# A change to a kernel

A Trainium2 kernel in Tile. Each change is traced through the code before it is run; then its result is given, and at the end why.

## The inputs

From the reference program:

~~~python
D_MODEL = 1024
BATCH = 1
SEQ = 256
DEPTH = 2
DEC_BATCH = 8
DEC_SEQ = 8
PAST_LEN = 256
PAGE_SIZE = 128
D_MIX = D_MODEL
HEAD_DIM = 64
D_ATT = (3 * D_MIX) // 8
D_REC = (3 * D_MIX) // 8
D_CONV = D_MIX - D_ATT - D_REC
N_HEADS_ATT = D_ATT // HEAD_DIM
N_HEADS_REC = D_REC // HEAD_DIM
DILATED_BRANCHES = ((128, 1), (512, 4), (2048, 16))
WIN_MAX = max(w for w, _ in DILATED_BRANCHES)
ROPE_THETA = 10000.0
CONV_WIDTH = 3
D_FF = -(-8 * D_MODEL // (3 * 256)) * 256
D_IN_PROJ = 3 * D_ATT + 4 * D_REC + 3 * D_CONV
Q_BLOCK = 128
REC_CHUNK = 64
NORM_EPS = 1e-6
kernel_name = 'hymba_dilated_hgrn2_shortconv_step'
_drawn_inputs = setup_inputs
def setup_inputs(seed: int = 0) -> dict:
    key = jax.random.key(seed)
    ks = jax.random.split(key, 20)
    wbuf = min(WIN_MAX, PAST_LEN)
    f32 = jnp.float32
    nrm = lambda k, s: jax.random.normal(k, s, f32)
    return {
        'x_prompt': nrm(ks[0], (BATCH, SEQ, D_MODEL)),
        'x_sample': nrm(ks[1], (DEC_BATCH, DEC_SEQ, D_MODEL)),
        'cache_k': nrm(ks[2], (DEPTH, DEC_BATCH, wbuf, N_HEADS_ATT, HEAD_DIM)),
        'cache_v': nrm(ks[3], (DEPTH, DEC_BATCH, wbuf, N_HEADS_ATT, HEAD_DIM)),
        'state_hgrn': 0.5 * nrm(ks[4], (DEPTH, DEC_BATCH, N_HEADS_REC, HEAD_DIM, HEAD_DIM)),
        'state_conv': nrm(ks[5], (DEPTH, DEC_BATCH, CONV_WIDTH - 1, D_CONV)),
        'c_prompt': nrm(ks[6], (BATCH, D_MODEL)),
        'c_sample': nrm(ks[7], (DEC_BATCH, D_MODEL)),
        'w_ada': 0.5 * D_MODEL ** -0.5 * nrm(ks[8], (DEPTH, D_MODEL, 6 * D_MODEL)),
        'b_ada': 0.01 * nrm(ks[9], (DEPTH, 6 * D_MODEL)),
        'w_in': D_MODEL ** -0.5 * nrm(ks[10], (DEPTH, D_MODEL, D_IN_PROJ)),
        'conv_w': CONV_WIDTH ** -0.5 * nrm(ks[11], (DEPTH, CONV_WIDTH, D_CONV)),
        'conv_b': 0.01 * nrm(ks[12], (DEPTH, D_CONV)),
        'hgrn_lb_logits': 0.5 * nrm(ks[13], (DEPTH, D_REC)),
        'hgrn_norm_w': 1.0 + 0.01 * nrm(ks[14], (DEPTH, D_REC)),
        'w_out': D_MIX ** -0.5 * nrm(ks[15], (DEPTH, D_MIX, D_MODEL)),
        'w_ffn_in': D_MODEL ** -0.5 * nrm(ks[16], (DEPTH, D_MODEL, 2 * D_FF)),
        'w_ffn_out': D_FF ** -0.5 * nrm(ks[17], (DEPTH, D_FF, D_MODEL)),
        'final_norm_w': 1.0 + 0.01 * nrm(ks[18], (D_MODEL,)),
    }
def setup_inputs(seed=0):
    import zlib
    import numpy as np
    out = dict(_drawn_inputs(seed))
    spreads = {}
    factors = {}
    for name, (base, spread) in spreads.items():
        noise = np.random.default_rng([zlib.crc32(name.encode()), seed]).standard_normal(out[name].shape)
        drawn = base * np.exp(spread * noise) if base else spread * noise
        out[name] = jnp.asarray(drawn.astype(out[name].dtype))
    for name, factor in factors.items():
        out[name] = (out[name] * factor).astype(out[name].dtype)
    return out
~~~

## The kernel

This version passes the check below. Parts that the changes do not touch are left out, as marked.

~~~python
from contextlib import ExitStack
import numpy as np
import concourse.bass as bass
import concourse.tile as tile
from concourse import mybir
from concourse._compat import with_exitstack
FT = mybir.dt.float32
FR = mybir.dt.float32r
I32 = mybir.dt.int32
AF = mybir.ActivationFunctionType
OP = mybir.AluOpType
AX = mybir.AxisListType
DEPTH, DM, SEQ, NB, DS, PAST = 2, 1024, 256, 8, 8, 256
NS = NB * DS
T = SEQ + NS
KT = DM // 128
HD = 64
DA = 384
DC = 256
NP = 3
# ... lines 21 to 24 left out
LEVELS = 7
RING, WSP = 7, 4
SLOT = 1024
QA, KA, VA, QR, FRG, IR, GR, BC, CC, XC = 0, 3, 6, 9, 12, 15, 18, 21, 23, 25
# ... lines 29 to 39 left out
        for _ in range(n):
# ... lines 41 to 66 left out
def trunk(ctx, tc, A):
# ... lines 68 to 81 left out
    V, S, G, P, D = (Engine(n) for n in ("vector", "scalar", "gpsimd", "tensor", "sync"))
    consts = ctx.enter_context(tc.tile_pool(name="consts", bufs=1))
    ring = ctx.enter_context(tc.tile_pool(name="ring", bufs=RING))
    wsp = ctx.enter_context(tc.tile_pool(name="wsp", bufs=WSP))
    work = ctx.enter_context(tc.tile_pool(name="work", bufs=2))
    psum = ctx.enter_context(tc.tile_pool(name="psum", bufs=1, space=PS))
    def ps_mm():
        return psum.tile([128, 512], FT, name="mm", tag="mm", bufs=3)
    def ps_s(shape):
        return psum.tile(list(shape), FT, name="s", tag="s", bufs=2)
    def bank_s():
        return ps_s([128, 512])
    def ps_t(shape):
        return psum.tile(list(shape), FT, name="t", tag="t", bufs=2)
    def ps_a(shape):
        return psum.tile(list(shape), FT, name="a", tag="a", bufs=1)
    def tmp(n=T):
        t = work.tile([128, T], FT, name="tmp", tag="tmp", bufs=5)
        return t[:, :n]
# ... lines 101 to 132 left out
    def pump():
        while True:
# ... lines 135 to 140 left out
            elif i < len(items) and (i - state["freed"] < RING or items[i] in early_raw):
                src, n = slot(items[i])
# ... lines 143 to 179 left out
        while next_kind() in ("ada", "ada0"):
# ... lines 181 to 189 left out
    sides, off, every, count, done = [], [], [6], [0], [0]
    def put_off(f, wait, fold=False):
        off.append((done[0] + wait, f, fold))
# ... lines 193 to 224 left out
    C = {}
# ... lines 226 to 239 left out
    def ada_step(bank=None):
# ... lines 241 to 247 left out
        ps = ada_ps[0][:, :256]
# ... lines 249 to 255 left out
        bank = ada_ps[0]
# ... lines 257 to 260 left out
        def end(sb):
            fd = fold if kind == "ada" else fold0 if k1 - k0 == 2 else fold1
            n = fd.shape[1]
            pt = bank[:, 256:256 + 2 * n].rearrange("p (j b) -> p j b", b=9)
# ... lines 265 to 279 left out
        while n and next_kind() in ("ada", "ada0"):
# ... lines 281 to 299 left out
        P.matmul(out, whi, xhi, start=start, stop=False)
        P.matmul(out, whi, xlo, start=False, stop=False)
        P.matmul(out, wlo, xhi, start=False, stop=stop)
    def mtile(kind, xs, order=None, bank=None, last=False):
        pieces = cut(take(kind), KT)
        ps = (bank or ps_mm)()
# ... lines 306 to 313 left out
    def mtiles(group, xs, order=None, before=None):
# ... lines 315 to 405 left out
    def hilo(hi, lo, src):
        S.activation(hi, src, AF.Copy)
        V.tensor_tensor(lo, src, hi, op=OP.subtract)
    sums = {}
# ... lines 410 to 422 left out
        S.activation(y, ps, AF.Abs_reciprocal_sqrt, bias=eps, scale=1.0 / width)
# ... lines 424 to 426 left out
        V.scalar_tensor_tensor(y, t, 1.5, y, op0=OP.add, op1=OP.mult)
# ... lines 428 to 452 left out
        def us_scale(self, E, k0, k1, first=False):
# ... lines 454 to 456 left out
        def us_norm(self, E, k0, k1, first=True):
# ... lines 458 to 472 left out
        m.us_scale(G, 0, KT, first=True)
        ps = ps_t([128, T])
# ... lines 475 to 483 left out
        m.us_norm(V, 0, 2, first=False)
# ... lines 485 to 514 left out
    def residual(l, g, m, ps):
        t = work.tile([128, NS], FT, name="rt")
        V.tensor_tensor(seqs(t), seqs(ps[:, SEQ:T]), per_seq(l, g + m), op=OP.mult)
        V.scalar_tensor_tensor(x[:, m, :SEQ], ps[:, :SEQ], mod[l][:, g + m, 0:1], x[:, m, :SEQ],
                               op0=OP.mult, op1=OP.add)
        V.tensor_tensor(x[:, m, SEQ:], x[:, m, SEQ:], t, op=OP.add)
        add_square(m)
    def warm(n, bank=None):
        ps = bank if bank is not None else ps_t([128, 128])
        for _ in range(n):
            P.matmul(ps[:, :128], ones, ones, start=True, stop=True, skip_group_check=True)
    def last_tile(l, m, ps):
        pinned.update(("vector", "scalar", "sync"))
        parts = ((0, SEQ), (SEQ, T))
        sq, t = tmp(), work.tile([128, NS], FT, name="rt")
        rb = work.tile([128, T], FT, name="rstd", bufs=1)
        sum_ps = ps_t([128, T])
        P.matmul(sum_ps, ones, sums["acc"], start=True, stop=False, skip_group_check=True)
        table(AF.Abs_reciprocal_sqrt, x[:, m - 1, 0:1])
        V.scalar_tensor_tensor(x[:, m, :SEQ], ps[:, :SEQ], mod[l][:, 40 + m, 0:1], x[:, m, :SEQ],
                               op0=OP.mult, op1=OP.add)
        V.tensor_tensor(seqs(t), seqs(ps[:, SEQ:T]), per_seq(l, 40 + m), op=OP.mult)
        V.tensor_tensor(x[:, m, SEQ:], x[:, m, SEQ:], t, op=OP.add)
# ... lines 538 to 540 left out
        for a, b in parts:
            S.activation(rb[:, a:b], sum_ps[:, a:b], AF.Abs_reciprocal_sqrt, bias=eps, scale=1.0 / DM)
        S.activation(x[:, m], x[:, m], AF.Copy, scale=fnw[:, m:m + 1])
        def newton(a, b):
            n = tmp()[:, a:b]
            V.scalar_tensor_tensor(n, sum_ps[:, a:b], EPS * DM, rb[:, a:b], op0=OP.add, op1=OP.mult)
            V.scalar_tensor_tensor(n, n, -0.5 / DM, rb[:, a:b], op0=OP.mult, op1=OP.mult)
            V.scalar_tensor_tensor(rb[:, a:b], n, 1.5, rb[:, a:b], op0=OP.add, op1=OP.mult)
        def out(E, name, y, k0, k1, a, b):
            V.tensor_tensor(y[:, k0:k1], x[:, k0:k1, a:b], rb[:, None, a:b].to_broadcast([128, k1 - k0, b - a]),
                            op=OP.mult)
            E.dma_start(A[name][:, k0:k1], y[:, k0:k1])
# ... lines 553 to 560 left out
    def begin():
# ... lines 562 to 567 left out
        S.activation(sil, cT, AF.Silu)
        table(AF.Abs_reciprocal_sqrt, sil[:, 0, 0:1])
        sq = [work.tile([128, T], FT, name="sqacc", bufs=1)] + [tmp() for _ in range(4)]
        sq += [wsp.tile([128, SLOT], FR, name="whi")[:, :T].bitcast(FT) for _ in range(3)]
        for k in range(KT):
            if k in (2, 5, 7):
                V.tensor_tensor(sq[k], x[:, k], x[:, k], op=OP.mult)
            else:
                S.activation(sq[k], x[:, k], AF.Square)
            if k in (3, 7):
                a, b = (0, 1) if k == 3 else (5, 7)
                V.tensor_tensor(sq[a], sq[a], sq[b], op=OP.add)
        sums["sq"] = [sq[k] for k in (2, 0, 3, 4, 6, 5)]
    def begin_sum():
        sums["ps"] = ps_t([128, T])
        for i, sq in enumerate(sums["sq"]):
            P.matmul(sums["ps"], ones, sq, start=i == 0, stop=i == len(sums["sq"]) - 1)
    def begin_rb():
        rb = work.tile([128, T], FT, name="rstd", bufs=1)
        inv_rms(rb, sums["ps"], DM)
        return rb
    late_cols = [("cos", T), ("sin", T), ("Bp", 384), ("Bs", PAST + 32), ("bmask", NB), ("sel", 64),
                 ("convw", DEPTH * 8), ("normw", DEPTH * NP), ("fnw", KT)]
    late = consts.tile([128, sum(n for _, n in late_cols)], FT, name="late")
    masks = consts.tile([128, LEVELS, 64], I32, name="masks")
# ... lines 593 to 596 left out
    normw = C["normw"].rearrange("p (l c) -> p l c", l=DEPTH)
    AT = consts.tile([128, 2, 2 * NP, 128], FT, name="AT")
    G.memset(AT, 0.0)
    ATs = consts.tile([128, NP, 64], FT, name="ATs")
    G.memset(ATs, 0.0)
    Qbd = consts.tile([128, NP, NB, 32], FT, name="Qbd")
    G.memset(Qbd, 0.0)
    lb = consts.tile([128, DEPTH, NP], FT, name="lb")
    lbc = consts.tile([128, DEPTH, NP], FT, name="lbc")
    def lower_bounds():
        mx = consts.tile([128, NP], FT, name="lmx")
        sm = consts.tile([128, 2, NP], FT, name="lsm")
        V.tensor_tensor(mx, logits[:, 0], logits[:, 1], op=OP.max)
        V.tensor_tensor(sm, logits, mx[:, None, :].to_broadcast([128, 2, NP]), op=OP.subtract)
        S.activation(sm, sm, AF.Exp)
        V.tensor_tensor(mx, sm[:, 0], sm[:, 1], op=OP.add)
        V.reciprocal(mx, mx)
        V.tensor_tensor(sm, sm, mx[:, None, :].to_broadcast([128, 2, NP]), op=OP.mult)
        V.tensor_tensor(mx, sm[:, 0], sm[:, 1], op=OP.add)
        V.tensor_tensor(lb[:, 0], sm[:, 0], sm[:, 0], op=OP.subtract)
        V.tensor_tensor(lb[:, 1], mx, sm[:, 0], op=OP.subtract)
        V.tensor_scalar(lbc, lb, -1.0, 1.0, op0=OP.mult, op1=OP.add)
    def heads(hp):
        return slice(64 * hp, 64 * hp + 64)
    def block_diagonal(q):
        for p in range(NP):
# ... lines 623 to 646 stand in the diff
            if len(a.shape) == 2:
                return a.rearrange("q (n two l) -> q n two l", two=2, l=2 ** (i - 1))[:, :, 1]
            return a.rearrange("q c (n two l) -> q c n two l", two=2, l=2 ** (i - 1))[:, :, :, 1]
        def keep(i, E, O, d):
            def put(dst, src):
                c = dst.shape[1]
                m = masks[:, i] if not i else later_half(masks[:, i], i)
                m = m.unsqueeze(1).to_broadcast([128, c] + list(m.shape[1:]))
                if i:
                    src = src.rearrange("q c (n l) -> q c n l", l=2 ** (i - 1))
                V.copy_predicated(later_half(dst, i), m, src)
            if i == 6:
                for par in range(2):
                    first = slice(64 * par, 64 * par + 32)
                    V.tensor_copy(AT[first, 0, :, 32:64], E[first])
                    S.activation(AT[first, 1, :, 32:64], O[first], AF.Copy)
                return
            put(AT[:, 0, :, 0:64], E)
            put(AT[:, 1, :, 0:64], O)
# ... lines 666 to 672 stand in the diff
                    P.matmul(ps[32 * j:32 * j + 32, u, :], Qbd[:, u // 2, b, :], s0[:, u // 2, b, :],
                             start=True, stop=True)
            so = mp.tile([128, 2 * NP, 64], FT, name="so", bufs=1)
            S.activation(so, ps, AF.Copy)
            return so
        def sample_outputs(so):
            d = ps_t([128, NP, NS])
            for p in range(NP):
                for hp in range(2):
                    P.matmul(d[heads(hp), p, :], ivs[heads(hp), p, :], ATs[heads(hp), p, :], start=p == 0, stop=False,
                             skip_group_check=True)
            for p in range(NP):
                for g in range(2):
                    for hp in range(2):
                        P.matmul(d[heads(hp), p, 32 * g:32 * g + 32], so[:, 2 * p + g, :], sel[:, hp, :], start=False,
# ... lines 688 to 694 stand in the diff
            for hp in range(2):
                S.activation(KTs[heads(hp)], pt[:, :, 64 * hp:64 * hp + 64], AF.Copy)
            return KTs
        def sample_values(p, F8):
            Vx = mp.tile([128, NB, 64], FT, name="Vx", tag="F2", bufs=1)
            G.tensor_tensor(Vx, ivs[:, p, None, :].to_broadcast([128, NB, 64]),
                            bmask[:, :, None].to_broadcast([128, NB, 64]), op=OP.mult)
            G.tensor_tensor(s0[:, p], s0[:, p], F8[:, p, SEQ // 8:, None].to_broadcast([128, NB, 64]), op=OP.mult)
            return Vx
        def sample_state(p, Vx, KTs):
            pS = [ps_s([128, 4, 64]) for _ in range(2)]
            for hp in range(2):
                for g in range(2):
                    t = slice(64 * hp + 32 * g, 64 * hp + 32 * g + 32)
                    P.matmul(pS[g][heads(hp)].rearrange("p b d -> p (b d)"), KTs[t, p, :],
                             Vx[t, 4 * g:4 * g + 4].rearrange("p b d -> p (b d)"), start=True, stop=True)
# ... lines 711 to 746 stand in the diff
                                Fh[:, :, :, 0, None].to_broadcast([128, NP, n, L]), op=OP.mult)
                S.activation(halves(Qn)[:, :, :, 0], halves(Q)[:, :, :, 0], AF.Copy)
            Kn = mp.tile([128, NP, W], FT, name=f"K{2 * L}", tag="Kr", bufs=2)
            V.tensor_tensor(halves(Kn)[:, :, :, 0], halves(K)[:, :, :, 0],
                            Fh[:, :, :, 1, None].to_broadcast([128, NP, n, L]), op=OP.mult)
            S.activation(halves(Kn)[:, :, :, 1], halves(K)[:, :, :, 1], AF.Copy)
# ... lines 753 to 788 stand in the diff
            S.activation(osq[:, :, c:c + n], d, AF.Square)
        S.activation(osq[:, :, SEQ:], o[:, :, SEQ:], AF.Square)
        d = ps_t([128, NP, 128])
        for p in range(NP):
            for hp in range(2):
                c = 128 * p + 64 * hp
                P.matmul(d[heads(hp), p, :], iv[:, 0, c:c + 64], AT[:, hp, p, :], start=True, stop=True)
        out(d, 0, 128)
        d = ps_t([128, NP, 128])
        for p in range(NP):
            for hp in range(2):
                c = 128 * p + 64 * hp
                P.matmul(d[heads(hp), p, :], iv[:, 1, c:c + 64], AT[:, hp, NP + p, :], start=True, stop=False)
            for hp in range(2):
                c = 128 * p + 64 * hp
                P.matmul(d[heads(hp), p, :], iv[:, 0, c:c + 64], cross[:, hp, p, :], start=False, stop=True)
        out(d, 128, 128)
        sample_state(0, Vx, KTs)
        Vx = sample_values(1, F8)
        yield
        KTp = mp.tile([128, 2, NP, 128], FT, name="KTp", tag="Kr", bufs=2)
        for j in range(2):
            pt = ps_t([128, NP, 128])
            for p in range(NP):
                P.transpose(pt[:, p, :], K[:, p, 128 * j:128 * j + 128], ident)
            S.activation(KTp[:, j], pt, AF.Copy)
        sample_state(1, Vx, KTs)
        Vx = sample_values(2, F8)
        yield
        def norm_head(p):
            ps = ps_t([128, T])
            P.matmul(ps, bones, osq[:, p], start=True, stop=True)
            inv_rms(osq[:, p], ps, HD)
            G.tensor_tensor(o[:, p], o[:, p], osq[:, p], op=OP.mult)
        norm_head(0)
        norm_head(1)
        pS = ps_s([128, NP, 64])
        for p in range(NP):
            for j in range(2):
                for hp in range(2):
                    c = 128 * p + 64 * hp
                    P.matmul(pS[heads(hp), p, :], KTp[:, j, p, 64 * hp:64 * hp + 64], iv[:, j, c:c + 64],
                             start=j == 0, stop=j == 1)
        hs = mp.tile([128, NP, 64], FT, name="hs", bufs=1)
        S.activation(hs, pS, AF.Copy)
        G.dma_start(A["o_hp"][l], hs)
        sample_state(2, Vx, KTs)
        norm_head(2)
        done()
    def rope(dst, ps):
        rot = tmp()
        for a, b, s in ((0, 32, -1.0), (32, 0, 1.0), (64, 96, -1.0), (96, 64, 1.0)):
            S.activation(rot[a:a + 32, :], ps[b:b + 32, :T], AF.Copy, scale=s)
        V.tensor_tensor(dst, ps[:, :T], cos, op=OP.mult)
        G.tensor_tensor(rot, rot, sin, op=OP.mult)
        V.tensor_tensor(dst, dst, rot, op=OP.add)
    def softmax(mp, sc, ps, bias, parts):
        n = parts[-1][1]
        V.scalar_tensor_tensor(sc[:, :n], ps[:, :n], HD ** -0.5, bias, op0=OP.mult, op1=OP.add)
        st = mp.tile([128, 3, 2], FT, name="smst", bufs=2)
        for i, (a, b) in enumerate(parts):
            V.tensor_reduce(st[:, 0, i:i + 1], sc[:, a:b], axis=AX.X, op=OP.max, negate=True)
        for i, (a, b) in enumerate(parts):
            S.activation(sc[:, a:b], sc[:, a:b], AF.Exp, bias=st[:, 0, i:i + 1], scale=1.0,
                         accum_out=st[:, 1, i:i + 1])
        m = len(parts)
        V.reciprocal(st[:, 2, :m], st[:, 1, :m])
        for i, (a, b) in enumerate(parts):
            V.tensor_scalar(sc[:, a:b], sc[:, a:b], st[:, 2, i:i + 1], None, op0=OP.mult)
    def attention(l, q, k, v, vs, mix, active, gate):
        with tc.tile_pool(name=f"att{l}", bufs=2) as mp:
            units = [("p", 0, p) for p in range(NP)] + [("s", g, p) for g in range(2) for p in range(NP)]
            sc, PT, po, Kc, Vc = {}, {}, {}, {}, {}
            def cached(of, name, i, behind=None):
                if NP <= i < len(units):
                    _, g, p = units[i]
                    of[i] = mp.tile([128, 4, PAST], FT, name=name, bufs=2 if of is Kc else 3)
                    if behind is not None:
                        G.tensor_copy(of[i][:, 0, 0:1], sc[behind][0][:, 0:1])
                    G.dma_start(of[i], A["ck" if of is Kc else "cv"][l, g, p])
            def scores(i):
                kind, g, p = units[i]
                sc[i] = [mp.tile([128, 384], FT, name="sc", bufs=5) for _ in range(2 if kind == "p" else 1)]
                if kind == "p":
                    pss = [ps_s([128, 384]) for _ in range(2)]
                    for a, b, n in ((0, 128, 128), (128, 384, 256)):
                        for hp in range(2):
                            r = heads(hp)
                            P.matmul(pss[hp][:, a:b], q[r, p, n - 128:n], k[r, p, 0:n], start=True, stop=True)
                    for hp in range(2):
                        softmax(mp, sc[i][hp], pss[hp], Bp, ((0, 128), (128, 384)))
                else:
                    ps = ps_s([128, PAST + 32])
# ... lines 882 to 887 left out
                    softmax(mp, sc[i][0], ps, Bs, ((0, PAST + 32),))
            def flip(i):
                kind, g, p = units[i]
                PT[i] = [mp.tile([128, 384], FT, name="PT", bufs=4) for _ in sc[i]]
                if kind == "p":
                    for hp in range(2):
                        pt = ps_t([128, 384])
                        for j in range(3):
                            P.transpose(pt[:, 128 * j:128 * j + 128], sc[i][hp][:, 128 * j:128 * j + 128], ident)
                        S.activation(PT[i][hp], pt, AF.Copy)
                else:
                    r = slice(32 * g, 32 * g + 32)
                    G.memset(PT[i][0][:, 256:384], 0.0)
                    pt = ps_t([128, 384])
                    for j in range(2):
                        P.transpose(pt[:, 128 * j:128 * j + 128], sc[i][0][:, 128 * j:128 * j + 128], ident)
                    P.transpose(pt[0:32, 256:384], sc[i][0][:, PAST:PAST + 32], ident)
                    S.activation(PT[i][0][:, 0:256], pt[:, 0:256], AF.Copy)
                    S.activation(PT[i][0][r, 256:384], pt[0:32, 256:384], AF.Copy)
            def values(i):
                kind, g, p = units[i]
                if kind == "p":
                    oa = ps_s([128, SEQ])
                    for hp in range(2):
                        c = 128 * p + 64 * hp
                        P.matmul(oa[heads(hp), 0:128], v[:, 0, c:c + 64], PT[i][hp][:, 0:128], start=True, stop=True)
                    for hp in range(2):
                        c = 128 * p + 64 * hp
                        P.matmul(oa[heads(hp), 128:256], v[:, 0, c:c + 64], PT[i][hp][:, 128:256], start=True, stop=False)
                    for hp in range(2):
                        c = 128 * p + 64 * hp
                        P.matmul(oa[heads(hp), 128:256], v[:, 1, c:c + 64], PT[i][hp][:, 256:384], start=False, stop=True)
                    hi, lo = mix[p]
                    hilo(hi[:, :SEQ], lo[:, :SEQ], oa)
                else:
                    pv = ps_s([128, 128])
                    for kt in range(3):
                        for j in range(4):
                            c = 128 * kt + 32 * j
                            vals = vs[:, 128 * p:128 * p + 128] if kt == 2 else Vc[i][:, j, 128 * kt:128 * kt + 128]
                            P.matmul(pv[32 * j:32 * j + 32, :], PT[i][0][:, c:c + 32], vals,
                                     start=kt == 0, stop=kt == 2)
                    po[i] = mp.tile([128, 128], FT, name="po")
                    S.activation(po[i], pv, AF.Copy)
            def place(i):
                kind, g, p = units[i]
                if kind == "p":
                    return
                pt = ps_t([128, 128])
                P.transpose(pt, po[i], ident)
                hi, lo = mix[p]
                c = SEQ + 32 * g
                for hp in range(2):
                    r = heads(hp)
                    hilo(hi[r, c:c + 32].rearrange("p (j t) -> p j t", j=4),
                         lo[r, c:c + 32].rearrange("p (j t) -> p j t", j=4),
                         pt[r, :].rearrange("p (j e) -> p j e", j=4)[:, :, 8 * hp:8 * hp + 8])
            block_diagonal(q)
            n = len(units)
            gates = list(range(NP))
            for i in range(n + 4):
                if i < 2:
                    cached(Kc, "Kc", i + NP, i - 1 if i else None)
                if 2 <= i < 5:
                    cached(Vc, "Vc", i + 1, i - 1)
                if 0 <= i - 3 < n:
                    while VA + 2 not in active:
                        yield
                    values(i - 3)
                    if i - 3 >= NP:
                        cached(Vc, "Vc", i)
                if 0 <= i - 2 < n:
                    flip(i - 2)
                if i < n:
                    scores(i)
                    if i >= NP:
                        cached(Kc, "Kc", i + 2)
                if i - 4 >= 0:
                    place(i - 4)
                while gates and (gates[0] + GR in active or i == n - 1):
                    if gates[0] + GR in active:
                        gate(gates.pop(0))
                        break
                    yield
                yield
    active = set()
    for l in range(DEPTH):
        with ExitStack() as mstack:
            mp = mstack.enter_context(tc.tile_pool(name=f"mix{l}", bufs=1))
            up = mp.tile([128, 2, SEQ + 2], FT, name="up")
            us = mp.tile([128, 2, NB, DS + 2], FT, name="us")
            c0 = mp.tile([128, 2, NB, 2], FT, name="c0")
            mh = mp.tile([128, KT, T], FR, name="mh")
            ml = mp.tile([128, KT, T], FR, name="ml")
            mix = [(mh[:, k], ml[:, k]) for k in range(KT)]
            qR = mp.tile([128, NP, T], FT, name="qR")
            kR = mp.tile([128, NP, T], FT, name="kR")
            gs = mp.tile([128, NP, T], FT, name="gs")
            cc = mp.tile([128, 2, T], FT, name="cc")
            v = mp.tile([128, 2, DA], FT, name="v")
            vs = mp.tile([128, DA], FT, name="vs")
            G.memset(vs[64:128], 0.0)
            o = mp.tile([128, NP, T], FT, name="o")
            hstack = ExitStack()
            hpool = hstack.enter_context(tc.tile_pool(name=f"hgrn{l}", bufs=1))
            s0 = hpool.tile([128, NP, NB, 64], FT, name="s0")
            q = hpool.tile([128, NP, T], FT, name="q", tag="Qr", bufs=2)
            f = hpool.tile([128, NP, T], FT, name="f", tag="f", bufs=1)
            kk = hpool.tile([128, NP, T], FT, name="kk", tag="Kr", bufs=2)
            iv = hpool.tile([128, 2, DA], FT, name="iv")
            ivs = hpool.tile([128, NP, 64], FT, name="ivs")
            def later(t, src, dst=None):
                first = t
                while len(first.shape) > 2:
                    first = first[:, 0]
                G.tensor_copy(first[:, 0:1], hl[:, KT - 1, 0:1].bitcast(FT))
                G.dma_start(t if dst is None else dst, src)
            def conv(j):
                w = convw[:, l, j]
                for dst, tap in ((cc[:, j, :SEQ], lambda i: up[:, j, i:i + SEQ]),
                                 (seqs(cc[:, j, SEQ:]), lambda i: us[:, j, :, i:i + DS])):
                    V.tensor_scalar(dst, tap(0), w[:, 0:1], w[:, 3:4], op0=OP.mult, op1=OP.add)
                    for i in (1, 2):
                        V.scalar_tensor_tensor(dst, tap(i), w[:, i:i + 1], dst, op0=OP.mult, op1=OP.add)
            def feature_out(t, ps):
                if FRG <= t < FRG + 3:
                    p = t - FRG
                    S.activation(f[:, p], ps[:, :T], AF.Sigmoid)
                    S.activation(kk[:, p], ps[:, :T], AF.Sigmoid, scale=-1.0)
                    V.tensor_scalar(f[:, p], f[:, p], lbc[:, l, p:p + 1], lb[:, l, p:p + 1], op0=OP.mult, op1=OP.add)
                    V.tensor_scalar(kk[:, p], kk[:, p], lbc[:, l, p:p + 1], None, op0=OP.mult)
                elif QR <= t < QR + 3:
                    S.activation(q[:, t - QR], ps[:, :T], AF.Copy)
                elif KA <= t < KA + 3 or QA <= t < QA + 3:
                    d, p = (kR, t - KA) if t >= KA else (qR, t - QA)
                    rope(d[:, p], ps)
                elif GR <= t < GR + 3:
                    silu(gs[:, t - GR], ps[:, :T])
                    active.add(t)
                elif IR <= t < IR + 3:
                    token_major(t - IR, ps, iv, iv_samples, iv_done)
                elif VA <= t < VA + 3:
                    token_major(t - VA, ps, v, v_samples, v_done)
                elif CC <= t < CC + 2:
                    S.activation(cc[:, t - CC], ps[:, :T], AF.Copy)
                elif XC <= t < XC + 2:
                    j = t - XC
                    V.tensor_tensor(up[:, j, 2:], cc[:, j, :SEQ], ps[:, :SEQ], op=OP.mult)
                    V.tensor_tensor(us[:, j, :, 2:], seqs(cc[:, j, SEQ:]), seqs(ps[:, SEQ:T]), op=OP.mult)
                    conv(j)
                else:
                    j = t - BC
                    oc = tmp()
                    V.tensor_tensor(oc, cc[:, j], ps[:, :T], op=OP.mult)
                    hilo(*mix[6 + j], oc)
            def gate(p):
                V.scalar_tensor_tensor(o[:, p], o[:, p], normw[:, l, p:p + 1], gs[:, p], op0=OP.mult, op1=OP.mult)
                hilo(*mix[3 + p], o[:, p])
            def silu(dst, src):
                e = tmp()
                S.activation(e, src, AF.Exp, scale=-1.0)
                S.activation(dst, src, AF.Copy)
                V.tensor_scalar(e, e, 1.0, None, op0=OP.add)
                V.reciprocal(e, e)
                V.tensor_tensor(dst, dst, e, op=OP.mult)
            def token_major(p, ps, dst, samples, done):
                a = gs[:, p]
                S.activation(a, ps[:, :T], AF.Copy)
                def turn():
                    pt = ps_mm()[:, :384].rearrange("q (j c) -> q j c", c=128)
                    for j in range(2):
                        P.transpose(pt[:, j, :], a[:, 128 * j:128 * j + 128], ident)
                    P.transpose(pt[0:NS, 2, :], a[:, SEQ:], ident)
                    S.activation(dst[:, :, 128 * p:128 * p + 128], pt[:, 0:2], AF.Copy)
                    samples(p, pt[0:NS, 2, :])
                    done(p)
                put_off(turn, 8)
            def iv_done(p):
                if p == 2:
                    active.add(IR + 2)
            def v_done(p):
                if p == 2:
                    active.add(VA + 2)
                    G.dma_start(A["o_vp"][l], v)
                    G.dma_start(A["o_vs"][l], vs[:NS])
            def iv_samples(p, a):
                for hp in range(2):
                    S.activation(ivs[heads(hp), p, :], a[:, 64 * hp:64 * hp + 64], AF.Copy)
            def v_samples(p, a):
                S.activation(vs[:NS, 128 * p:128 * p + 128], a, AF.Copy)
            if l == 0:
                early_raw["ada0", 1, 0] = s0.rearrange("p a b c -> p (a b c)")[:, :SLOT]
                pinned.update(("vector", "scalar", "sync"))
                first = start()
                pinned.difference_update(("vector", "scalar", "sync"))
                later(late, A["late"])
                later(masks.bitcast(FT), A["masks"], masks)
                later(s0, A["s0"][0])
            else:
                first = mtiles(group, h, before=before)
                later(s0, A["s0"][l])
            later(c0, A["c0"][l])
            G.memset(up[:, :, 0:2], 0.0)
            G.tensor_copy(us[:, :, :, 0:2], c0)
            for t, ps in zip(WIN_TILES, first):
                feature_out(t, ps)
            active.clear()
# ... lines 1095 to 1103 stand in the diff
            if l == 0:
                add_hgrn()
            for t in WIN_TILES[len(first):]:
                if t == VA:
                    G.dma_start(A["o_kT"][l], kR)
                    sides.append(attention(l, qR, kR, v, vs, mix, active, gate))
                feature_out(t, mtile("win", h, bank=bank_s if l and t == QR else None))
                if t == QR + 2:
                    add_hgrn()
            G.dma_start(A["o_cp"][l], up[:, :, SEQ:])
            G.dma_start(A["o_cs"][l], us[:, :, :, DS:])
            order = [3, 4, 5, 6, 7, 0, 1, 2]
            for m, ps in enumerate(mtiles(take3("wout"), mix, order, before=lambda k: finish_sides() if k == 0 else None)):
                residual(l, 16, m, ps)
            xp = mstack.enter_context(tc.tile_pool(name=f"spare{l}", bufs=1))
            preload("wfi", l, [xp.tile([128, SLOT], FT, name=f"raw{i}") for i in range(3)])
            for m in range(3, KT - 1):
                residual(l, 16, m, mtile("wout", mix, order, bank=bank_s if m == 3 else None))
            ps = mtile("wout", mix, order, last=True)
            group, before = norm(lambda: residual(l, 16, KT - 1, ps), l, 24, 32, "wfi")
        with tc.tile_pool(name=f"ffn{l}", bufs=1) as fp:
            ah = fp.tile([128, KF, T], FR, name="ah")
            al = fp.tile([128, KF, T], FR, name="al")
            act = [(ah[:, k], al[:, k]) for k in range(KF)]
            def gated(k, pg, pu):
                a = tmp()
                S.activation(a, pg[:, :T], AF.Silu)
                V.tensor_tensor(a, a, pu[:, :T], op=OP.mult)
                hilo(*act[k], a)
            pend = mtiles(group, h, before=before)
            for k in range(KF):
                while len(pend) < 2:
                    pend.append(mtile("wfi", h, bank=bank_s if k == 1 else None))
                gated(k, pend.pop(0), pend.pop(0))
            if l < DEPTH - 1:
                preload("win", l + 1, [fp.tile([128, SLOT], FT, name=f"raw{i}") for i in range(5)])
            for m in range(KT):
                ps = ps_mm()
# ... lines 1142 to 1148 left out
                if m < KT - 1:
                    residual(l, 40, m, ps)
                    if l == DEPTH - 1:
                        S.activation(x[:, m], x[:, m], AF.Copy, scale=fnw[:, m:m + 1])
                elif l < DEPTH - 1:
# ... lines 1154 to 1156 left out
def _constants():
# ... lines 1158 to 1168 left out
    def bias(d):
        n = np.zeros(d.shape)
# ... lines 1171 to 1180 left out
    masks = np.zeros((128, LEVELS, 64), np.int32)
    s, t = (np.arange(128) % 64)[:, None], np.arange(64)[None, :]
    masks[:, 0] = s == t
    for lv in range(1, LEVELS):
        L = 2 ** (lv - 1)
        masks[:, lv] = (s // (2 * L) == t // (2 * L)) & (s % (2 * L) < L) & (t % (2 * L) >= L)
    c["masks"] = masks
# ... lines 1188 to 1191 left out
def _feat(a, n):
    a = a.reshape(a.shape[:-1] + (n, 128))
    return np.moveaxis(a, -1, 0)
def _layout(i):
    f = {k: np.asarray(v) for k, v in i.items()}
    d = _constants()
    xt = np.concatenate([f["x_prompt"].reshape(SEQ, DM), f["x_sample"].reshape(NS, DM)], axis=0)
# ... lines 1199 to 1205 left out
    for k0, k1, _ in START:
# ... lines 1207 to 1215 left out
    d["early"] = np.concatenate([d.pop(n).reshape(128, -1) for n in names], axis=1)
# ... lines 1217 to 1248 left out
def kernel(**inputs):
# ... lines 1250 to 1262 left out
    vs = r["o_vs"].reshape(DEPTH, NB, DS, 6, HD)
    hp = r["o_hp"].transpose(0, 2, 1, 3).reshape(DEPTH, 1, 6, HD, HD)
    hs = r["o_hs"].transpose(0, 3, 2, 1, 4).reshape(DEPTH, NB, 6, HD, HD)
    cp = r["o_cp"].transpose(0, 3, 2, 1).reshape(DEPTH, 1, 2, DC)
# ... lines 1267 to 1271 left out
~~~

## The check

Each version is built for the chip and then run in the instruction-level simulator with its race detector on. The run must end, and the outputs must be finite and agree with the reference within bounds. A version can fail by a data race, a semaphore race, a deadlock, NaN or inf, wrong values, a read of memory that it has not written, or a refusal by the build. The simulator fills memory that was never written with NaN and refuses most reads of bytes that still belong to an earlier tile. Tile gives a tile its slot at its first write; tiles of one tag take their slots in the order in which the code first writes them, while other ready work may be reordered; a deadlock over slots is found when the kernel is built.

## Change 1, to the kernel above

~~~diff
--- before.py
+++ after.py
@@ -623,24 +623,23 @@
             for hp in range(2):
                 G.tensor_copy(Qbd[heads(hp), p, :, 8 * hp:8 * hp + 8], seqs(q[heads(hp), p, SEQ:]))
     def hgrn(l, mp, q, f, kk, iv, ivs, s0, o, active, done):
-        def level(i, Qt, Kt, sample):
+        def level(i, Qt, Kt, bank, d=None):
             w, m = 32 if i else 64, 32 if i == 6 else 64
-            E, O = ps_s([128, 2 * NP, w]), ps_s([128, 2 * NP, w])
+            E, O = (t[:, :2 * NP * w].rearrange("q (c n) -> q c n", n=w) for t in bank)
             for cp in range(2):
                 for p in range(NP):
                     for par in range(2):
                         c = 64 * (2 * cp + par)
-                        for hp, d in enumerate((E, O)):
-                            P.matmul(d[64 * par:64 * par + m, NP * cp + p, :], Kt[heads(hp), p, c:c + m],
+                        for hp, e in enumerate((E, O)):
+                            P.matmul(e[64 * par:64 * par + m, NP * cp + p, :], Kt[heads(hp), p, c:c + m],
                                      later_half(Qt[heads(hp), p, c:c + 64], i), start=True, stop=True)
-            d = None
-            if sample:
-                d = ps_t([128, NP, w])
+            if d is not None:
+                d = d[:, :NP * w].rearrange("q (c n) -> q c n", n=w)
                 for p in range(NP):
                     for hp in range(2):
                         P.matmul(d[heads(hp), p, :], Kt[heads(hp), p, SEQ:], later_half(Qt[heads(hp), p, SEQ:], i),
                                  start=True, stop=True)
-            return E, O, d
+            return i, E, O, d
         def later_half(a, i):
             if not i:
                 return a
@@ -666,7 +665,7 @@
             if d is not None:
                 put(ATs, d)
         def from_states():
-            ps = ps_t([128, 2 * NP, 64])
+            ps = ps_mm()[:, :2 * NP * 64].rearrange("q (u d) -> q u d", d=64)
             for u in range(2 * NP):
                 for j in range(4):
                     b = 4 * (u % 2) + j
@@ -688,7 +687,7 @@
                                  stop=True, skip_group_check=True)
             V.tensor_copy(o[:, :, SEQ:], d)
         def transposed_samples(K8):
-            pt = ps_t([64, NP, 128])
+            pt = ps_mm()[0:64, :NP * 128].rearrange("q (p d) -> q p d", d=128)
             for p in range(NP):
                 P.transpose(pt[:, p, :], K8[:, p, :], ident)
             KTs = mp.tile([128, NP, 64], FT, name="KTs", bufs=1)
@@ -711,36 +710,16 @@
             for g in range(2):
                 V.tensor_tensor(s0[:, p, 4 * g:4 * g + 4], s0[:, p, 4 * g:4 * g + 4], pS[g], op=OP.add)
             G.dma_start(A["o_hs"][l, :, p], s0[:, p])
-        Q = mp.tile([128, NP, T], FT, name="Q1", tag="Qr", bufs=2)
-        V.tensor_tensor(Q, q, f, op=OP.mult)
-        got = level(0, q, kk, True)
-        keep(0, *got)
-        yield
-        K, F = kk, f
-        L = 1
-        for i in range(1, 9):
-            got = None
-            if i <= 6:
-                got = level(i, Q, K, i <= 3)
-            elif i == 7:
-                E, O = ps_s([128, 2 * NP, 64]), ps_s([128, 2 * NP, 64])
-                for cp in range(2):
-                    for p in range(NP):
-                        for hp, d in enumerate((E, O)):
-                            c = 128 * cp
-                            P.matmul(d[0:64, NP * cp + p, :], K[heads(hp), p, c:c + 64], Q[heads(hp), p, c + 64:c + 128],
-                                     start=True, stop=True)
-            else:
-                cross = mp.tile([128, 2, NP, 128], FT, name="cross", tag="f", bufs=1)
-                E, O = ps_s([128, NP, 128]), ps_s([128, NP, 128])
-                for p in range(NP):
-                    for hp, d in enumerate((E, O)):
-                        P.matmul(d[:, p, :], K[heads(hp), p, 0:128], Q[heads(hp), p, 128:256], start=True, stop=True)
+        def two(tile):
+            return [tile([128, 512]) for _ in range(2)]
+        def merge(Q, K, F, i):
+            L = 2 ** (i - 1)
             W = T if L <= 4 else SEQ
             n = W // (2 * L)
             def halves(t):
                 return t[:, :, :W].rearrange("p c (n two l) -> p c n two l", two=2, l=L)
             Fh = F[:, :, :W // L].rearrange("p c (n two) -> p c n two", two=2)
+            Qn = Fn = None
             if i < 8:
                 Qn = mp.tile([128, NP, W], FT, name=f"Q{2 * L}", tag="Qr", bufs=2)
                 V.tensor_tensor(halves(Qn)[:, :, :, 1], halves(Q)[:, :, :, 1],
@@ -753,36 +732,68 @@
             if i < 8:
                 Fn = mp.tile([128, NP, W // (2 * L)], FT, name=f"F{2 * L}", bufs=1)
                 V.tensor_tensor(Fn, Fh[:, :, :, 0], Fh[:, :, :, 1], op=OP.mult)
-                F = Fn
-                Q = Qn
-            K = Kn
-            if got:
-                keep(i, *got)
-            elif i == 7:
+            return Qn, Kn, Fn
+        Q = mp.tile([128, NP, T], FT, name="Q1", tag="Qr", bufs=2)
+        V.tensor_tensor(Q, q, f, op=OP.mult)
+        a, b = two(ps_s), two(ps_t)
+        got = [level(0, q, kk, a, b[0][:, 192:384]), level(1, Q, kk, b, b[1][:, 192:384])]
+        K, F = kk, f
+        for i in (1, 2):
+            Q, K, F = merge(Q, K, F, i)
+            if i == 1:
+                Q2, K2 = Q, K
+        for e in got:
+            keep(*e)
+        yield
+        a, b = two(ps_s), two(ps_t)
+        got = [level(2, Q2, K2, a, a[0][:, 192:384]), level(3, Q, K, b, b[0][:, 192:384])]
+        Q, K, F = merge(Q, K, F, 3)
+        K8, F8 = mp.tile([128, NP, NS], FT, name="K8", bufs=1), F
+        block_diagonal(Q)
+        G.tensor_copy(K8, K[:, :, SEQ:])
+        Q2, K2 = Q, K
+        Q, K, F = merge(Q, K, F, 4)
+        for e in got:
+            keep(*e)
+        yield
+        got = [level(4, Q2, K2, two(ps_s)), level(5, Q, K, two(ps_t))]
+        so = from_states()
+        Q2, K2, F = merge(Q, K, F, 5)
+        Q, K, F = merge(Q2, K2, F, 6)
+        for e in got:
+            keep(*e)
+        yield
+        a, b = two(ps_s), two(ps_t)
+        got = level(6, Q2, K2, a)
+        E, O = (t[:, :2 * NP * 64].rearrange("q (c n) -> q c n", n=64) for t in b)
+        for cp in range(2):
+            for p in range(NP):
                 for hp, d in enumerate((E, O)):
-                    S.activation(AT[0:64, hp, :, 64:128], d[0:64], AF.Copy)
-                S.activation(AT[64:128, :, :, 64:128].rearrange("p a b d -> p (a b) d"),
-                             AT[64:128, :, :, 0:64].rearrange("p a b d -> p (a b) d"), AF.Copy)
-                G.memset(AT[64:128, :, :, 0:64].rearrange("p a b d -> p (a b) d"), 0.0)
-            else:
-                for hp, d in enumerate((E, O)):
-                    S.activation(cross[:, hp], d, AF.Copy)
-            L *= 2
-            if L == 8:
-                K8, F8 = mp.tile([128, NP, NS], FT, name="K8", bufs=1), F
-                block_diagonal(Q)
-                G.tensor_copy(K8, K[:, :, SEQ:])
-            if i == 5:
-                so = from_states()
-            elif i == 6:
-                while IR + 2 not in active:
-                    yield
-                sample_outputs(so)
-            elif i == 7:
-                KTs = transposed_samples(K8)
-            elif i == 8:
-                Vx = sample_values(0, F8)
+                    c = 128 * cp
+                    P.matmul(d[0:64, NP * cp + p, :], K[heads(hp), p, c:c + 64], Q[heads(hp), p, c + 64:c + 128],
+                             start=True, stop=True)
+        Q, K, F = merge(Q, K, F, 7)
+        K8th, K = K, merge(Q, K, F, 8)[1]
+        keep(*got)
+        for hp, d in enumerate((E, O)):
+            S.activation(AT[0:64, hp, :, 64:128], d[0:64], AF.Copy)
+        S.activation(AT[64:128, :, :, 64:128].rearrange("p a b d -> p (a b) d"),
+                     AT[64:128, :, :, 0:64].rearrange("p a b d -> p (a b) d"), AF.Copy)
+        G.memset(AT[64:128, :, :, 0:64].rearrange("p a b d -> p (a b) d"), 0.0)
+        KTs = transposed_samples(K8)
+        yield
+        cross = mp.tile([128, 2, NP, 128], FT, name="cross", tag="f", bufs=1)
+        E, O = ps_s([128, NP, 128]), ps_s([128, NP, 128])
+        for p in range(NP):
+            for hp, d in enumerate((E, O)):
+                P.matmul(d[:, p, :], K8th[heads(hp), p, 0:128], Q[heads(hp), p, 128:256], start=True, stop=True)
+        for hp, d in enumerate((E, O)):
+            S.activation(cross[:, hp], d, AF.Copy)
+        while IR + 2 not in active:
             yield
+        sample_outputs(so)
+        Vx = sample_values(0, F8)
+        yield
         osq = mp.tile([128, NP, T], FT, name="osq", tag="Qr", bufs=2)
         def out(d, c, n):
             V.tensor_copy(o[:, :, c:c + n], d)
@@ -1095,9 +1106,9 @@
             def hgrn_done():
                 hstack.close()
                 active.remove("hgrn")
-                every[0] = 7
+                every[0] = 8
             def add_hgrn():
-                every[0] = 6
+                every[0] = 8
                 count[0] = -6
                 active.add("hgrn")
                 sides.append(hgrn(l, hpool, q, f, kk, iv, ivs, s0, o, active, hgrn_done))
~~~

### Trace

1. The hunks, in order.
- `level`: `E`, `O` become views of passed-in banks, columns 0 to `6*w`; the sample product `d` becomes a passed-in view.
- `from_states`, `transposed_samples`: move from tag "t" to tag "mm" (3 slots).
- The loop over `i` becomes `two`, `merge` and a first round with levels 0 and 1; tags "s", "t", "Qr", "Kr", `F2` to `F128`.
- Unrolled rounds: levels (2,3), (4,5), (6,7), then 8; `keep` follows two merges; `sample_outputs` follows `cross`.
- `every[0]` goes from 7 and 6 to 8.

2. Columns of the shared banks. Round 1: level 0 has w=64, so `E`, `O` fill columns 0:384 of `a[0]`, `a[1]`. Its `d` needs 3*64 = 192 columns: `b[0][:, 192:384]`. Level 1 has w=32: `E`, `O` take 0:192 of `b[0]`, `b[1]`, and `d` takes `b[1]` 192:288. Round 2: w=32 for both levels, `E` in 0:192, `d` in 192:288 of `a[0]` and `b[0]`. All ranges are disjoint and below 512.

3. Does a `start=True` matmul spoil a neighbour in the bank? The Trainium skill, "PSUM — Partial Sum Buffer", states that the first-matmul flag clears bits over the bank and quadrants, not data. Every matmul in `level` is `start=True, stop=True`, so nothing accumulates afterwards; the data of level 0's `d` survives level 1's writes to `b[0]`.

4. Row tiles. The same page states that two TensorE writes from different row tiles of one tiling mode into one bank and quadrant collide. The operand rows are `Kt[heads(hp), ...]`: rows 0:64 for hp=0, rows 64:128 for hp=1. This is why `E` (hp=0) and `O` (hp=1) have separate banks. Inside `d`, hp=0 writes partitions 0:64 and hp=1 writes 64:128, different quadrants. With `d` in a tile of its own that was sufficient; `d` now shares a bank with `E` or `O`.

5. Round 1 in written TensorE order.
- Level 0 main: `a[0]` from rows 0:64, `a[1]` from rows 64:128.
- Level 0 `d` into `b[0]`: (p, hp=0) rows 0:64 to partitions 0:64; (p, hp=1) rows 64:128 to partitions 64:128. The last is p=2, hp=1.
- Level 1 main, cp=0, p=0: par=0, hp=0 writes `b[0]` partitions 0:64 from rows 0:64; par=0, hp=1 writes `b[1]`; par=1, hp=0 writes `b[0]` partitions 64:128 from rows 0:64.
That third matmul hits the bank and quadrants 2-3 that `d` (p=2, hp=1) wrote from rows 64:128, two matmuls earlier. The columns differ (0:32 against 320:384), so no data dependency links them, and the collision rule is by bank and quadrant, not address.

6. What orders that pair? Level 1 reads `Q`, written by `V.tensor_tensor(Q, q, f, op=OP.mult)`, which needs none of level 0's matmuls; a wait on that VectorE multiply is no completion signal for them. Both sit on the TensorE queue only. The Trainium skill, "TensorE: Matmul & The Clock Gate", states that matmuls start and end in program order yet overlap in time when they occupy different row groups, so program order does not separate them.

7. The second case needs no argument about `Q`. Level 1's last main matmuls, cp=1, p=2: par=0, hp=1 writes `b[1]` partitions 0:64 from rows 64:128; par=1, hp=0 writes `b[0]`; par=1, hp=1 writes `b[1]` partitions 64:128. Then `d` (p=0, hp=0) writes `b[1]` partitions 0:64 from rows 0:64, reading the same `Q` and `kk` tiles. Bank `b[1]`, quadrants 0-1, receives writes from both row tiles three instructions apart with nothing printed between them. In round 2, `d` (p=0, hp=1) from rows 64:128 lands in `a[0]` partitions 64:128 just after `E` (par=1, rows 0:64) wrote there; `b[0]` repeats it for level 3. The `Engine` wrapper behind `P.matmul` is left out. On the printed lines this is a PSUM bank conflict.

8. Slots of "Qr" (2), in first-write order: `q`, `Q1`, `Q2`, `Q4`, ... Does a merge wait on a level written later? `Q2` needs `q` released: readers are `Q1`'s multiply and level 0, both earlier. `Q4` needs `Q1`: level 1, merge 1. `Q8` needs `Q2`: level 2 (round 2, before merge 3), merge 2. `Q16` needs `Q4`: level 3, merge 3. `Q32` needs `Q8`: `block_diagonal`, level 4, merge 4. `Q64` needs `Q16`: level 5, merge 5. `Q128` needs `Q32`: level 6, merge 6. `osq` needs `Q64`: level 7, merge 7. `Qr` closes, each reader preceding the writer.

9. "Kr" runs in parallel: `K128` needs `K32` (level 6, merge 6); `K256` needs `K64` (level 7, merge 7); `KTp` needs `K128`, read by merge 8 and the cross matmuls, which precede it. After `K8th, K = K, merge(Q, K, F, 8)[1]`, `K8th` is `K128` and `K` is `K256`, matching the old loop; `Q` stays `Q128`.

10. PSUM slots. Each round takes both "s" and both "t" slots; `keep` reads them before the `yield`. Round 2's level 2 waits on round 1's `keep`, which follows merges 1 and 2 on VectorE; those wait only on levels 0 and 1. No cycle forms. "mm": `from_states` and `transposed_samples` each hold one slot, freed by the `S.activation` in the same function. The interleaving code in lines 193 to 224 is left out.

11. Values. Level i must see the Q and K of width 2^(i-1): level 2 gets `Q2`, level 3 `Q4`, level 4 the pair after merge 3, level 5 after merge 4, level 6 after merge 5, level 7 after merge 6. `K8`, `F8` and `Qbd` follow merge 3, as `L == 8` did. `from_states` reads `s0` before `sample_values` scales it. `ATs` is complete after round 2. `keep(6)` precedes the shift of `AT[64:128]`. `cross` (tag "f", 1 slot) needs `f` released; its last reader is merge 1. `iv` and `ivs` readers all follow the `IR + 2` wait. The arithmetic is unchanged.

12. `every[0] = 8` shifts the pace of side work; the code that uses it is left out.

13. Weighing. Shapes, slots and values close. The open fault is steps 5 to 7: matmuls from rows 0:64 and rows 64:128 writing one bank and quadrant, in `b[0]` and `b[1]` in round 1 and again in round 2, with queue order alone between them. It stands in the first round of layer 0's `hgrn`, independent of data. A refusal at build is possible but not shown by any printed line. The forecast is a PSUM bank conflict reported as a data race.

Verdict before the run: it fails with a data race (chance of passing: 30 in 100).

### Result

The version failed with a data race.

~~~text
PsumBankConflict: PSUM bank conflict (core 0): PE WRITE(t_771) and the earlier PE WRITE(t_771) both use PSUM bank 0, partitions 64-95, and nothing orders them: the earlier instruction is PE instruction #359 and engine PE is only synchronized with PE instructions through #268. PSUM collision: two Tensor Engine matmuls from different row tiles (stationary operands at SBUF partitions 64 and 0, tiling mode 64x64) write the same PSUM bank quadrant (partitions 64-127 and 64-127) without ordering. The PE array runs different row tiles of one tiling mode concurrently; on trn2 this is NRT error 1004 (PSUM_COLLISION) at 4 or more fp32 columns per matmul and silently wrong sums at 1-2 columns.
Prior Instruction I-802 :  PE Matmult out=[dt.float32@t_771_set+33088:[[512, 64], [1, 64]]] in=[dt.float32@q_118_set+62336:[[960, 64], [1, 64]], dt.float32@kk_120_set+62336:[[960, 64], [1, 64]]] start_tensor_calc=True stop_tensor_calc=True tile_size=(64, 64) tile_position=(64, 64)  update:S[PE_49]+=7
Current Instruction I-805 :  PE Matmult out=[dt.float32@t_771_set+32768:[[512, 64], [1, 32]]] in=[dt.float32@Q1_767_set+65:[[960, 64], [2, 32]], dt.float32@kk_120_set+64:[[960, 64], [1, 64]]] start_tensor_calc=True stop_tensor_calc=True tile_size=(64, 64) tile_position=(0, 64) 
~~~

## Trying a fix

Step 5 names this pair. In `t_771`, I-802 at column 320 (33088 - 32768) is level 0's `d`, p=2, hp=1, from rows 64; I-805 at column 0 is level 1's `E` from rows 0. Every `d` needs a bank without `E` or `O`; round 2 too.

~~~diff
--- before.py
+++ after.py
@@ -737,5 +737,6 @@
         V.tensor_tensor(Q, q, f, op=OP.mult)
         a, b = two(ps_s), two(ps_t)
-        got = [level(0, q, kk, a, b[0][:, 192:384]), level(1, Q, kk, b, b[1][:, 192:384])]
+        sp = ps_mm()
+        got = [level(0, q, kk, a, sp[:, 0:192]), level(1, Q, kk, b, sp[:, 192:288])]
         K, F = kk, f
         for i in (1, 2):
@@ -747,5 +748,6 @@
         yield
         a, b = two(ps_s), two(ps_t)
-        got = [level(2, Q2, K2, a, a[0][:, 192:384]), level(3, Q, K, b, b[0][:, 192:384])]
+        sp = ps_mm()
+        got = [level(2, Q2, K2, a, sp[:, 0:96]), level(3, Q, K, b, sp[:, 96:192])]
         Q, K, F = merge(Q, K, F, 3)
         K8, F8 = mp.tile([128, NP, NS], FT, name="K8", bufs=1), F
~~~

In `sp`, partitions 0:64 are written only from rows 0:64 and partitions 64:128 only from rows 64:128, for both levels; `a` and `b` keep one row tile per bank. Columns reach 288 of 512. The new risk is one of three "mm" slots held until `keep`; a running `mtile` likely holds one more, so a slot should remain. Faults hidden in the left-out pacing around `every[0] = 8` are the main doubt, and a pass is more likely than not. Chance of passing: 77 in 100.

The patched version passed the check.

The pass confirms that the bank conflict is gone, though the patched version was not run on a chip. The patch cures the fault and gives up the packing of `d` beside `E` or `O`, holding an "mm" slot until `keep`. "Every `d` needs a bank without `E` or `O`" is too strong: a half of `d` may share a bank fed by its own row tile. The `mtile` slot count and the pacing were guesses at left-out lines. Neither hunk was tested alone.

## Why change 1 failed

The rule is from the Trainium skill, "PSUM — Partial Sum Buffer": unordered TensorE writes from different row tiles of one tiling mode into one bank and quadrant collide, whatever their columns. These writes have 64 and 32 columns, within the message's "4 or more", for which it names error 1004 on trn2. Before the change, `d = ps_t([128, NP, w])` had its own bank, and its two halves went to different quadrants.

The trace in hindsight. Steps 4 to 6 decided it, and step 5 named the reported pair.

One count in step 5 is false: "two matmuls earlier". The `d` write is three matmuls earlier, with two between.

Step 7 rested on the left-out `Engine` wrapper adding no ordering. The message settles that for the reported pair, and the result settles step 13's doubt about a build refusal. The further pairs of step 7 were not reported before the run stopped; the patched version removes them as well.

Steps 10 and 12 rested on left-out interleaving code. The failing version reached the simulator, so the build found no slot deadlock in it. The patched version also passed with `every[0] = 8` and with an "mm" slot held longer, and its outputs bear out the values of step 11. Step 10 is too broad: level 7's views in `b` are read by `S.activation`, not by `keep`, and the round of level 8 takes both "s" slots but only one "t" slot, in `sample_outputs`.

To carry over. When a change packs a further matmul output into free columns of a PSUM bank, list for each bank and quadrant the start partition of every writer's operands. Writers from different row tiles of one tiling mode need separate banks or quadrants, or explicit ordering, since disjoint columns and queue order do not separate them.
